# A change to a kernel

A Trainium2 kernel in raw Bass. Each change is traced through the code before it is run; then its result is given, and at the end why.

## The inputs

From the reference program:

~~~python
D_MODEL = 1024
BATCH = 1
SEQ = 256
DEPTH = 2
N_MIXERS = 2
NORM_EPS = 1e-6
GDN_K_HEADS = 8
GDN_V_HEADS = 16
GDN_HEAD_K = 128
GDN_HEAD_V = 128
GDN_CONV = 4
GDN_CHUNK = 64
GDN_QK = GDN_K_HEADS * GDN_HEAD_K
GDN_V = GDN_V_HEADS * GDN_HEAD_V
GDN_CONV_DIM = 2 * GDN_QK + GDN_V
GDN_PROJ = GDN_CONV_DIM + GDN_V + 2 * GDN_V_HEADS
SC_WIDTH = 2 * D_MODEL
SC_CONV = 3
SC_PROJ = 4 * SC_WIDTH
N_GDN_LAYERS = (DEPTH + 1) // 2
N_SC_LAYERS = DEPTH // 2
DEPTH_2 = 1
RET_HEADS = D_MODEL // 256
RET_QK_DIM = D_MODEL
RET_V_DIM = 2 * D_MODEL
RET_HEAD_QK = RET_QK_DIM // RET_HEADS
RET_HEAD_V = RET_V_DIM // RET_HEADS
RET_CHUNK = 128
ROPE_BASE = 10000.0
GN_EPS = 1e-5
CONV_DIM = D_MODEL
CONV_WIDTH = 31
LN_EPS = 1e-5
RMS_EPS = 1e-6
IN_SPLITS = (RET_QK_DIM, RET_QK_DIM, RET_V_DIM, RET_V_DIM, CONV_DIM, CONV_DIM, CONV_DIM, D_MODEL, D_MODEL)
IN_WIDTH = sum(IN_SPLITS)
_drawn_inputs = setup_inputs
def setup_inputs(seed=0):
    out = dict(first_inputs(seed))
    for name, value in second_inputs(seed + 1).items():
        if name != "x":
            out[name + "_2"] = value
    return out
def setup_inputs(seed=0):
    import zlib
    import numpy as np
    out = dict(_drawn_inputs(seed))
    spreads = {}
    factors = {'b_ada_2': 4.65,
     'pre_norm_g_2': 8.0,
     'conv_b_2': 23.637,
     'conv_ln_g_2': 8.0,
     'conv_ln_b_2': 42.948,
     'post_norm_g_2': 8.0}
    for name, (base, spread) in spreads.items():
        noise = np.random.default_rng([zlib.crc32(name.encode()), seed]).standard_normal(out[name].shape)
        drawn = base * np.exp(spread * noise) if base else spread * noise
        out[name] = __import__('jax').numpy.asarray(drawn.astype(out[name].dtype))
    for name, factor in factors.items():
        out[name] = (out[name] * factor).astype(out[name].dtype)
    return out
~~~

## The kernel

This version passes the check below. Parts that the changes do not touch are left out, as marked.

~~~python
import math
from contextlib import ExitStack
import numpy as np
import concourse.bass as bass
from concourse import mybir
F32 = mybir.dt.float32
F32R = mybir.dt.float32r
I32 = mybir.dt.int32
ACT = mybir.ActivationFunctionType
ALU = mybir.AluOpType
AX_X = mybir.AxisListType.X
P = 128
SEQ = 256
NT = SEQ // P
D = 1024
KT = D // P
KH2 = KT // 2
ROPE_BASE = 10000.0
RMS_EPS = 1e-6
NORM_EPS = 1e-5
VH, KH = 16, 8
# ... lines 22 to 28 left out
CW = 31
# ... lines 30 to 43 left out
CC = 256
RING = 4
PHASES = [("qkv", 16), ("z", 8), ("gdn_out", 8), ("sc_in", 32), ("sc_out", 8), ("glu", 8), ("qk", 8), ("v", 8),
# ... lines 47 to 50 left out
CW2 = 2 * CC
# ... lines 52 to 54 left out
COUNT = dict(PHASES)
# ... lines 56 to 60 left out
ADA = 3
# ... lines 62 to 80 left out
def build(nc, x_in, pre_norm_w, post_norm_w, gdn_w_in, gdn_conv_w, gdn_A_log, gdn_dt_bias, gdn_norm_w, gdn_w_out,
# ... lines 82 to 84 left out
    with ctx:
        def sem(name):
            return ctx.enter_context(nc.semaphore(name))
# ... lines 88 to 102 left out
        K = 1024
        o_raw = top[0]
        raw = [new(f"w_raw{s}", [P, KT, CC]) for s in range(RING)]
        w_hi = [new(f"w_hi{s}", [P, KH2, CC], F32R) for s in range(4)]
        w_lo = [new(f"w_lo{s}", [P, KH2, CC], F32R) for s in range(4)]
# ... lines 108 to 110 left out
        hT_hi, hT_lo = hT[:, :, 0, :], hT[:, :, 1, :]
# ... lines 112 to 115 left out
        ident, ones = const[:, C_ID, :], const[:, C_ONE, :]
# ... lines 117 to 120 left out
        bg = new("bg", [P, SEQ])
# ... lines 122 to 124 left out
        wdec = new("wdec", [P, VH])
        lnss, rk, epsq, lnr = (at(n, o_ada + 6 * K + 64 * s, [P, NT, KH]) for s, n in enumerate(("lnss", "rk", "epsq", "lnr")))
        ngk, nb = (at(n, o_ada + 6 * K + 256 + 128 * s, [P, NT, VH]) for s, n in enumerate(("ngk", "nb")))
        acols = new("acols", [P, 4])
        mod = new("mod", [P, 3 * KT])
        gain1, gain2 = new("gain1", [P, 2 * KT]), new("gain2", [P, KT])
        eps_r, eps_n = new("eps_r", [P, 1]), new("eps_n", [P, 1])
        warm = new("warm", [P, 3])
        ss, ms, part, rstd, yss = new("ss", [P, 4]), new("ms", [P, 4]), new("part", [P, 4]), new("rstd", [P, 4]), new("yss", [P, NT, D // CW2])
# ... lines 134 to 136 left out
        xn = at("xn", o_ar, [P, NT, D])
        hx = at("hx", o_ar + 8 * K, [P, KT, SEQ])
        junk = at("junk", o_ar + 8 * K, [P, NT, D])
        vecs = at("vecs", o_ada + 4 * K, [P, 4, P])
# ... lines 141 to 144 left out
        PT = at("PT", o_ar + 48 * K, [P, NT, VH, P])
# ... lines 146 to 151 left out
        LT = at("LT", o_yT, [P, NT, VH, P])
# ... lines 153 to 157 left out
        S = [qkvT[:, 0:VH, 0:P], S1[:, :, :]]
# ... lines 159 to 186 left out
        glu, rp1, rp2 = (at(n, o_t + 2 * s * K, [P, 2, SEQ]) for s, n in enumerate(("glu", "rp1", "rp2")))
        lnm = at("lnm", o_t + 7 * K, [P, 2, SEQ])
# ... lines 189 to 200 left out
        psum = ctx.enter_context(nc.psum_tensor("psum", [P, 8, 512], F32))
        def bank(b, inner=SEQ):
            return psum[:, b, :].rearrange("p (a n) -> p a n", n=inner)
        raw_ready = [sem(f"raw_ready{s}") for s in range(RING)]
        hi_ready, lo_ready = sem("hi_ready"), sem("lo_ready")
        half_done = sem("half_done")
        bank_free = sem("bank_free")
        ada_ready = [sem(f"ada_ready{s}") for s in range(ADA)]
        ada_used = sem("ada_used")
        x_loaded = [sem(f"x_loaded{t}") for t in range(NT)]
        vecs_loaded, small_loaded, ba_loaded, rope_loaded = (
            sem(n) for n in ("vecs_loaded", "small_loaded", "ba_loaded", "rope_loaded"))
        row_loaded, decay_loaded, cleared, padded = (
            sem(n) for n in ("row_loaded", "decay_loaded", "cleared", "padded"))
        small_turned, small_ready = sem("small_turned"), sem("small_ready")
        pre_ss, pre_rstd, xn_ready = sem("pre_ss"), sem("pre_rstd"), sem("xn_ready")
        turned, hx_ready, hhi_ready, h_ready = (
            sem(n) for n in ("turned", "hx_ready", "hhi_ready", "h_ready"))
        y_ready, post_rstd = sem("y_ready"), sem("post_rstd")
# ... lines 220 to 227 stand in the diff
        nbT_ready, blocks_out, turned_out, solve_loaded = (
            sem(n) for n in ("nbT_ready", "blocks_out", "turned_out", "solve_loaded"))
        tap0, tap_step, qkv_ready = sem("tap0"), sem("tap_step"), sem("qkv_ready")
# ... lines 231 to 233 left out
        bg_turned, bgt_ready, eg_ready = sem("bg_turned"), sem("bgt_ready"), sem("eg_ready")
        sq_ready, l2_sum, epsq_ready = sem("sq_ready"), sem("l2_sum"), sem("epsq_ready")
        v_turned, vb_ready, k_turned, ktok_ready = (
# ... lines 237 to 245 stand in the diff
        w6_done, z6_ready, s6_done, s6_ready = (
            sem(n) for n in ("w6_done", "z6_ready", "s6_done", "s6_ready"))
        kdec_ready, u_done, u_ready, o0_done, s1_done, s1_ready = (
# ... lines 249 to 256 left out
        mod_done, mod_ready, gain2_ready = sem("mod_done"), sem("mod_ready"), sem("gain2_ready")
# ... lines 258 to 263 left out
        ln_sum_step = sem("ln_sum_step")
        cv_step, mean_done, xc_ready, a2_ready, var_done, ln_step = (
            sem(n) for n in ("cv_step", "mean_done", "xc_ready", "a2_ready", "var_done", "ln_step"))
# ... lines 267 to 274 stand in the diff
        step_b = BS * P + BS
        step_h = NB * step_b
        l_dram = nc.dram_tensor("l_scratch", (NT * VH * step_h,), F32, kind="Internal").ap()
# ... lines 278 to 280 left out
        g_dram = nc.dram_tensor("g_scratch", (VH, SEQ), F32, kind="Internal").ap()
# ... lines 282 to 298 left out
        def _(sp):
# ... lines 300 to 303 left out
            def chunk(g, slot, src, wait=True):
                if wait:
                    sp.wait_ge(lo_ready, g * 2 - 2 * (RING - 1))
                o = raw[slot][:, :, :] if src.shape[-1] == CC else wide(raw[slot])
                sp.dma_start(o, src).then_inc(raw_ready[slot], 16)
            def phase(name, where, with_ada=False, start=0, of=cols):
                g0 = FIRST[name]
                def step(i):
                    for j in range(4):
                        w, r0, c = where(i, j)
                        g = i * 4 + (g0 + j)
                        chunk(g, j, of(w, r0, c))
                        if with_ada and j < ADA:
                            if not isinstance(i, int):
                                sp.wait_ge(ada_used, i * ADA + (j + 1))
                            sp.dma_start(ada[j][:, :], w_ada_2[0][bass.ds(i * P, P), j * D:(j + 1) * D]).then_inc(ada_ready[j], 16)
                if with_ada:
                    step(0)
                    start = 1
                if COUNT[name] // 4 - start > 1:
                    with sp.Fori(start, COUNT[name] // 4) as i:
                        step(i)
                else:
# ... lines 327 to 337 stand in the diff
            sp.dma_start(vecs[:, 0, :], gdn_conv_w[0].rearrange("j (n p) -> (j n) p", p=P)).then_inc(taps_loaded, 16)
            sp.dma_start(raw[0][:, KH2:KT, :], qkv_cols(0)[:, KH2:KT, :]).then_inc(raw_ready[0], 16)
            chunk(1, 1, qkv_cols(1), wait=False)
            chunk(2, 2, qkv_cols(2), wait=False)
            ba0 = GQKV + GV
            sp.wait_ge(padded, 1)
            sp.dma_start(ba_raw[:, :, 0:VH], cols(gdn_w_in[0], 0, ba0, VH)).then_inc(ba_loaded, 16)
            sp.dma_start(ba_raw[:, :, G_ROW:G_ROW + VH], cols(gdn_w_in[0], 0, ba0 + VH, VH)).then_inc(ba_loaded, 16)
            chunk(3, 3, qkv_cols(3), wait=False)
            for at_row, v in ((V_PRE2, pre_norm_g_2), (V_BADA, b_ada_2), (V_CB, conv_b_2),
                              (V_LG, conv_ln_g_2), (V_LB, conv_ln_b_2), (V_C, c_2)):
                n = v.shape[0] * v.shape[1] // P
                sp.dma_start(vecs[at_row:at_row + n, 1, :], v.rearrange("l (k p) -> (l k) p", p=P)).then_inc(vecs_loaded, 16)
            sp.dma_start(vecs[V_SC:P, 1, :], sc_conv_w[0].rearrange("j (n p) -> (j n) p", p=P)).then_inc(vecs_loaded, 16)
            sp.dma_start(vecs[:, 2, :], conv_w_2[0, 0:16].rearrange("j (n p) -> (j n) p", p=P)).then_inc(vecs_loaded, 16)
            sp.dma_start(vecs[0:120, 3, :], conv_w_2[0, 16:CW].rearrange("j (n p) -> (j n) p", p=P)).then_inc(vecs_loaded, 16)
            sp.dma_start(acols[G_ROW:G_ROW + VH, 0:1], gdn_A_log.rearrange("l h -> h l")).then_inc(small_loaded, 16)
# ... lines 355 to 445 left out
        def _(pe):
            def product(o, l_hi, l_lo, r_hi, r_lo, start, stop):
# ... lines 448 to 454 stand in the diff
                    s = j % 2 * 2 + h
                    pe.wait_ge(lo_ready, i * 8 + (2 * (g0 + j) + h + 1))
                    for m in range(2):
# ... lines 458 to 470 stand in the diff
                    pe.wait_ge(lo_ready, i * 8 + (2 * (g0 + j) + h + 1))
                    for m in range(2):
# ... lines 473 to 480 stand in the diff
            def wide_piece(g, h, m, b, a_hi, a_lo, k, start, stop):
                s, mine = g % 2 * 2 + h, slice(m * P, (m + 1) * P)
                for e in range(2):
                    ka = k + 2 * h + e
                    mm = product(psum[:, b + m, :], a_hi[:, ka, mine], a_lo[:, ka, mine], wide(w_hi[s])[:, e, :], wide(w_lo[s])[:, e, :],
                                 start and h == 0 and e == 0, stop and h == 1 and e == 1)
                return mm
            def wide_half(g, h, b, a_hi, a_lo, k, start, stop, operand=None):
                if operand is not None:
                    pe.wait_ge(operand[0], operand[1] + k // 2 + h + 1)
                pe.wait_ge(lo_ready, 2 * g + h + 1)
                for m in range(NT):
                    mm = wide_piece(g, h, m, b, a_hi, a_lo, k, start, stop)
                mm.then_inc(half_done, 1)
# ... lines 495 to 506 left out
            def wide_phase(name, a_hi, a_lo, operand=None, beside=None, upto=None):
                g0 = FIRST[name]
                for c in range(upto or COUNT[name]):
                    g = g0 + c
                    if name == "conv_out" and c % 2 == 0:
                        pe.wait_ge(bank_free, g0 + 2 * c)
                    elif c % 2 == 0:
                        pe.wait_ge(bank_free, g + 2)
# ... lines 515 to 519 left out
            def wide_deep(name, a_hi, a_lo, operand, start=0, beside=None):
                g0 = FIRST[name]
                for c in range(start, COUNT[name]):
                    if c % 4 == 0:
                        pe.wait_ge(bank_free, g0 + c // 2 + 2)
                    if c == COUNT[name] - 1 and beside is None:
                        wide_last(g0 + c, c // 4 * 2, a_hi, a_lo, c % 4 * KH2)
                        return
                    for h in range(2):
# ... lines 529 to 548 stand in the diff
            def keep_clock(times):
                for _ in range(times):
                    pe.matmul(bank(1, P)[:, 0:C_LOW + 1, :], ident, const[:, 0:C_LOW + 1, :], start=True, stop=True)
            def pre_norm(n, fill=(0, 0)):
                for t in range(NT):
                    keep_clock(fill[t])
                    for k in range(KT):
                        if k % KH2 == 0:
                            pe.wait_ge(xn_ready, (NT * n + t) * 2 + k // KH2 + 1)
# ... lines 558 to 566 stand in the diff
            def squares(n):
                pe.wait_ge(sq_ready, n + 1)
                for m in range(2):
# ... lines 570 to 587 left out
            def beside_qkv(c):
# ... lines 589 to 595 left out
                if c == 3:
# ... lines 597 to 600 left out
                    mm.then_inc(small_turned, 1)
                if c == 5:
                    pe.wait_ge(g_ready, NT)
                    for t in range(NT):
                        mm = pe.transpose(bank(6, P)[:, t, :], bg[:, t * P:(t + 1) * P], ident)
                    mm.then_inc(bg_turned, 1)
                    pe.matmul(psum[:, 6, SEQ:SEQ + VH], bg[:, P - 1:P].to_broadcast([P, P]), ident[:, G_ROW:G_ROW + VH], start=True,
                              stop=True).then_inc(bg_turned, 1)
                for n in KEYS.get(c, ()):
                    keys_by_queries(n // NT, n % NT)
# ... lines 611 to 617 stand in the diff
                    pe.wait_ge(lt_ready, NT * NPAIR)
                if c < 4:
                    squares(4 + c)
                if c == 0:
                    for n in range(2):
                        for a in range(HG):
                            mm = pe.transpose(bank(5 + n, P)[:, a, :], qkvT[:, KT + HG * n + a, 0:P], ident)
                        mm.then_inc(k_turned, 1)
                if 1 <= c < 5:
                    pe.wait_ge(qkv_ready, COUNT["qkv"])
# ... lines 628 to 735 left out
            for r in range(ROUNDS):
# ... lines 737 to 756 left out
                if r >= OUT_FROM:
                    c, h = (r - OUT_FROM) // 2, (r - OUT_FROM) % 2
                    wide_half(FIRST["gdn_out"] + c, h, 0, yT_hi, yT_lo, c * KH2, c == 0, False, (y_op_ready, 0))
            wide_deep("gdn_out", yT_hi, yT_lo, (y_op_ready, 0), start=(ROUNDS - OUT_FROM) // 2)
# ... lines 761 to 767 stand in the diff
            for q in range(P // BS):
                mm = pe.matmul(psum[q * BS:(q + 1) * BS, 0, 0:3 * KT], fold[:, :], mod_p[:, :, q], start=True, stop=True)
            mm.then_inc(mod_done, 1)
            pre_norm(2, (4, 0))
# ... lines 772 to 783 stand in the diff
                    pe.wait_ge(rp_step, 2 * RH)
                if c < RH:
                    b = psum[:, 4 + c, :]
                    for o, keys, queries in ((b[:, 0:SEQ], slice(0, P), slice(0, SEQ)), (b[:, SEQ:SEQ + P], slice(P, SEQ), slice(P, SEQ))):
# ... lines 788 to 857 left out
        def _(act):
            def split_hi(g0, i, j, h):
                if isinstance(i, int) and g0 + 4 * i + j >= CHUNKS:
                    return
                slot = j % RING
                if h == 0 and (g0, i, j) != (0, 0, 0):
                    act.wait_ge(raw_ready[slot], i * 16 + 16 * ((g0 + j) // RING + 1))
                act.wait_ge(half_done, i * 8 + (2 * (g0 + j) + h + 1))
                act.activation(w_hi[j % 2 * 2 + h][:, :, :], raw[slot][:, h * KH2:(h + 1) * KH2, :], ACT.Copy).then_inc(hi_ready, 1)
# ... lines 867 to 869 left out
            def chunks(name, each=None, unroll=False, ahead=0, held=0, upto=None):
                g0 = FIRST[name]
                def step(i):
                    for j in range(4 if upto is None else min(4, upto - 4 * i)):
                        if not unroll or ahead <= 4 * i + j < COUNT[name] - held:
                            split_ahead(g0, i, j)
                        elif held and 4 * i + j == COUNT[name] - 1:
                            split_hi(g0, i, j + 1, 1)
                        if j == 0 and name in HANDED and READ_BY[name] == "act":
                            act.wait_ge(bank_free, 4 + g0)
                        if each is not None:
                            each(i, j, i * 8 + (2 * (g0 + j) + 6))
# ... lines 882 to 886 left out
            def x_square(n, t, q):
                c = slice(q * CW2, (q + 1) * CW2)
                if n == 0:
                    act.wait_ge(x_loaded[t], 16)
                else:
                    act.wait_ge(x_ready, (NT * (n - 1) + t) * OUT_PIECES + q + 1)
                act.activation(junk[:, t, c], x[:, t, c], ACT.Square, scale=D ** -0.5, accum_out=ss[:, 2 * t + q:2 * t + q + 1]).then_inc(pre_ss, 1)
            def x_root(n, t):
# ... lines 895 to 918 stand in the diff
                if n == 0:
                    split_hi(0, 0, 1, 0)
            def y_square(n, b, block, t):
                return act.activation(junk[:, t, block * CW2:(block + 1) * CW2], psum[:, b + t, :], ACT.Square, scale=D ** -0.5,
                                      accum_out=yss[:, t, block:block + 1])
            def y_root(t):
                return act.activation(ms[:, 2 + t:3 + t], yss[:, t, 1:2], ACT.Sqrt, bias=part[:, 2 + t:3 + t]).then_inc(post_std, 1)
            def y_norm(n, name):
                mid, last = (COUNT[name] - 2 if n == 2 else COUNT[name] // 2 - 1), COUNT[name] - 1
                def each(i, j, done):
                    c = 4 * i + j
                    if c == mid:
                        act.wait_ge(half_done, done)
# ... lines 932 to 971 left out
            def exps(n):
# ... lines 973 to 977 left out
                for e in range(2):
                    two = PT[:, c, HG * p + 2 * e:HG * p + 2 * e + 2, :]
                    i = act.activation(two, two, ACT.Exp, scale=1.0 if n in FALLS_ORDER else -1.0, bias=lnr[:, c, 2 * p + e:2 * p + e + 1])
                i.then_inc(e_ready, 1)
            def keep_scores(n):
                act.wait_ge(kq_ready, n + 1)
                kq = psum[:, KEY_BANK[n], :].rearrange("p (e s n) -> p e s n", e=2, s=2)
                act.activation(kept[:, (n - LATE) // 2, (n - LATE) % 2, :, :], kq[:, :, 0, :], ACT.Copy).then_inc(e_ready, 1)
            def silu(c):
                act.wait_ge(bank_free, 4 + c + 1)
                act.activation(qkvT[:, 2 * QKV[c]:2 * QKV[c] + 2, :], cacc[c % 2][:, :, :], ACT.Silu).then_inc(qkv_ready, 1)
            def squares(n):
# ... lines 990 to 993 left out
                act.activation(sq[n % 2][:, :, :], qkvT[:, 2 * QKV[n]:2 * QKV[n] + 2, :], ACT.Square).then_inc(sq_ready, 1)
            act.activation(warm[:, 0:1], eps_r[:, :], ACT.Silu)
            for c in range(COUNT["qkv"]):
                split_hi(0, 0, c + 1, 1)
                if c == 6:
# ... lines 999 to 1005 stand in the diff
                    gate_exps()
                for n in EXPS.get(c, ()):
# ... lines 1008 to 1010 left out
                split_hi(0, 0, c + 2, 0)
                if c == 11:
                    act.wait_ge(small_turned, 4)
                    act.activation(nbT[:, :], psum[0:NT * VH, 6, 0:P], ACT.Copy).then_inc(nbT_ready, 1)
                if c == 3:
                    act.wait_ge(small_loaded, SMALL)
                    act.wait_ge(ba_done, 1)
                    act.wait_ge(cleared, 1)
                    act.activation(bg[0:VH, :], psum[0:VH, 6, 0:SEQ], ACT.Sigmoid).then_inc(beta_ready, 1)
# ... lines 1020 to 1135 left out
            def sc_each(i, j, done):
# ... lines 1137 to 1143 left out
                act.wait_ge(half_done, done)
                act.wait_ge(bank_free, i * 4 + (4 + g + j - 1))
                act.activation(sc_part[:, j % 2, :, :], psum[:, 2 * j:2 * j + 2, SEQ:2 * SEQ], ACT.Copy).then_inc(sc_act, 1)
                if j == 3:
                    act.wait_ge(bank_free, i * 4 + (4 + g + 4))
                    act.activation(sc_z[:, :, :], sc_zs[:, :, :], ACT.Silu).then_inc(sc_act, 1)
                    act.wait_ge(sc_step, i * 6 + 6)
                    act.activation(yT_hi[:, bass.ds(i * 2, 2), :], sc_yz[:, :, :], ACT.Copy).then_inc(yhi_ready, 1)
            chunks("sc_in", sc_each)
            halves = y_norm(1, "sc_out")
            def beside_sc_out(i, j, done):
                halves(i, j, done)
                if i == 1 and j == 0:
                    act.wait_ge(ang_step, ANGLE_STEPS)
# ... lines 1158 to 1164 stand in the diff
                    act.wait_ge(half_done, done)
                    act.activation((glu, rp1)[j // 2][:, :, :], bank(j), ACT.Sigmoid).then_inc(glu_ready, 1)
            chunks("glu", glu_each)
            chunks("qk")
            def tokens_out(dst, func):
                def each(i, j, done):
                    if j % 2:
                        act.wait_ge(half_done, done)
                        act.activation(dst[:, :, bass.ds(i * 1024 + j // 2 * CW2, CW2)], psum[:, j - 1:j + 1, :], func).then_inc(bank_free, 2)
                return each
            def channels_out(dst, func):
                def each(i, j, done):
                    act.wait_ge(half_done, done)
                    act.activation(dst[:, bass.ds(i * 8 + 2 * j, 2), :], bank(j), func).then_inc(bank_free, 1)
# ... lines 1179 to 1213 left out
            def layer_norm(i, j, done):
# ... lines 1215 to 1223 left out
                if c == 4:
                    for n in range(KT):
                        act.wait_ge(lns_ready, n // 2 + 1)
                        act.activation(cv[:, n, :], cv[:, n, :], ACT.Silu, scale=par[:, 1, V_LG + n:V_LG + n + 1],
                                       bias=par[:, 1, V_LB + n:V_LB + n + 1]).then_inc(lna_ready, 1)
# ... lines 1229 to 1250 left out
        def _(pool):
# ... lines 1252 to 1259 left out
            def mask(n):
                p, c = n // NT, n % NT
                mine = PT[:, c, HG * p:HG * (p + 1), :]
# ... lines 1263 to 1305 left out
        def _(dve):
            def part_lo(o, whole, hi):
                return dve.tensor_tensor(o, whole, hi.bitcast(F32), ALU.subtract)
            def split_lo(g0, i, j, h):
                if isinstance(i, int) and g0 + 4 * i + j >= CHUNKS:
                    return
                s = j % 2 * 2 + h
                dve.wait_ge(hi_ready, i * 8 + (2 * (g0 + j) + h + 1))
                part_lo(w_lo[s][:, :, :], raw[j % RING][:, h * KH2:(h + 1) * KH2, :], w_hi[s][:, :, :]).then_inc(lo_ready, 1)
            def chunks(name, each=None, unroll=False, before_last=None, ahead=0, held=0, upto=None, lead=None):
# ... lines 1316 to 1318 left out
                def step(i):
                    for j in range(4 if upto is None else min(4, upto - 4 * i)):
                        if not unroll or ahead <= 4 * i + j:
                            split_lo(g0, i, j + 1, 1)
                            if not held or 4 * i + j < COUNT[name] - 1:
                                split_lo(g0, i, j + 2, 0)
                        if j == 0 and name in HANDED and READ_BY[name] == "dve":
                            dve.wait_ge(bank_free, 4 + g0)
                        if each is not None:
                            each(i, j, i * 8 + (2 * (g0 + j) + 6))
# ... lines 1329 to 1337 left out
            def x_part(n, t):
                dve.wait_ge(pre_ss, (NT * n + t) * 2 + 1)
                dve.tensor_scalar(part[:, t:t + 1], ss[:, 2 * t:2 * t + 1], RMS_EPS, None, ALU.add).then_inc(pre_rstd, 1)
            def x_rstd(n, t):
                dve.wait_ge(pre_std, NT * n + t + 1)
                dve.reciprocal(rstd[:, t:t + 1], ms[:, t:t + 1]).then_inc(pre_rstd, 1)
            def normed(n, t):
                dve.wait_ge(pre_rstd, (NT * n + t) * 2 + 2)
                for q in range(2):
                    c = slice(q * CW2, (q + 1) * CW2)
# ... lines 1348 to 1358 stand in the diff
                        i = dve.tensor_scalar(hx[:, k, :], bank(4 + kp)[:, k % 2, :], gain(k), shift(k), ALU.mult, ALU.add)
                    i.then_inc(hx_ready, 1)
                for kp in range(KT // 2):
# ... lines 1362 to 1368 stand in the diff
                    else:
                        for k in (2 * kp, 2 * kp + 1):
                            i = dve.scalar_tensor_tensor(out=hT_lo[:, k, :], in0=bank(4 + kp)[:, k % 2, :], scalar=gain(k),
                                                         in1=hT_hi[:, k, :].bitcast(F32), op0=ALU.mult, op1=ALU.subtract)
                    i.then_inc(h_ready, 1)
                    if n == 0 and kp == KT // 4 - 1:
                        split_lo(0, 0, 0, 1)
                if n == 0:
                    between()
# ... lines 1378 to 1382 left out
            def x_next(n, t, scaled):
                dve.wait_ge(post_std, NT * n + t + 1)
                dve.reciprocal(rstd[:, 2 + t:3 + t], ms[:, 2 + t:3 + t]).then_inc(post_rstd, 1)
# ... lines 1386 to 1391 left out
            def y_norm(n, name, between=None):
                mid, last = (COUNT[name] - 2 if n == 2 else COUNT[name] // 2 - 1), COUNT[name] - 1
                g0 = FIRST[name]
                def each(i, j, done):
# ... lines 1396 to 1401 left out
                    if c == last:
# ... lines 1403 to 1415 left out
                        if n < 2:
                            x_rstd(n + 1, 1)
                            normed(n + 1, 1)
# ... lines 1419 to 1421 left out
            dve.memset(eps_r[:, :], RMS_EPS)
            dve.memset(eps_n[:, :], NORM_EPS)
# ... lines 1424 to 1432 stand in the diff
            pre_norm(0, lambda k: gain1[:, k:k + 1], between=between)
            split_lo(0, 0, 1, 0)
            dve.wait_ge(small_ready, 2)
            gr = slice(G_ROW, G_ROW + VH)
# ... lines 1437 to 1460 left out
            def products(n):
# ... lines 1462 to 1465 left out
                mine, theirs = (o[:, c, HG * p:HG * (p + 1), :].rearrange("p (e h) n -> p e h n", h=2) for o in (PT, LT))
# ... lines 1467 to 1472 left out
            def late_product(n):
# ... lines 1474 to 1476 left out
                mine = PT[:, c, HG * p:HG * (p + 1), :].rearrange("p (e h) n -> p e h n", h=2)
                q = kept[:, (n - LATE) // 2, (n - LATE) % 2, :, :].rearrange("p e (h n) -> p e h n", h=1).to_broadcast([P, 2, 2, P])
                dve.tensor_tensor(mine, mine, q, ALU.mult).then_inc(pt_ready, 1)
            for c in range(COUNT["qkv"]):
                if c == 6:
# ... lines 1482 to 1485 left out
                    dve.tensor_scalar(lnr[:, :, :], lnss[:, :, :], -0.5, None, ALU.mult).then_inc(ngk_ready, 1)
                    dve.wait_ge(ngk_ready, 1)
                    for t in range(NT):
                        i = dve.tensor_tensor(twos(ngk[:, t, :]), over(lnr[:, t, :], P, 2), twos(bgt[:, t, gr]), ALU.subtract)
# ... lines 1490 to 1496 stand in the diff
                split_lo(0, 0, c + 1, 1)
                for n in FALLS_V.get(c, ()):
                    falls(n)
                split_lo(0, 0, c + 2, 0)
                if c == 3:
                    dve.wait_ge(small_loaded, SMALL)
                    dve.wait_ge(ba_done, 1)
                    dve.tensor_scalar(gz[gr, :], psum[gr, 6, 0:SEQ], acols[gr, 1:2], None, ALU.add).then_inc(gate_v, 1)
# ... lines 1505 to 1507 left out
                    dve.scalar_tensor_tensor(out=gs[gr, :], in0=gz[gr, :], scalar=0.0, in1=gs[gr, :], op0=ALU.max, op1=ALU.add).then_inc(gate_v, 1)
# ... lines 1509 to 1528 left out
            def solve_op(j, second):
# ... lines 1530 to 1532 left out
                mine = outer[:, 0:n * m].rearrange("p (r c) -> p r c", c=m)
# ... lines 1534 to 1700 left out
            def modulation(n):
                before = ADA * (KT + 1) + 1 + 2 * n
# ... lines 1703 to 1746 left out
            def conv_op(pair, tap, e):
                n, step = 2 * pair + e, 2 * CW * pair + 2 * tap + e
# ... lines 1749 to 1828 left out
            def split_two(q):
                for kp in (2 * q, 2 * q + 1):
                    pair = slice(2 * kp, 2 * kp + 2)
                    dve.wait_ge(yhi_ready, 2 * KT + kp + 1)
                    part_lo(yT_lo[:, pair, :], bank(4 + kp % 4), yT_hi[:, pair, :]).then_inc(y_op_ready, 1)
# ... lines 1834 to 1840 left out
            def layer_norm(i, j, done):
                c = 4 * i + j
                if c == 0:
# ... lines 1844 to 1857 stand in the diff
                if c == 5:
                    for q, pair in enumerate(pairs):
                        dve.wait_ge(lna_ready, 2 * q + 2)
                        dve.tensor_tensor(cv[:, pair, :], cv[:, pair, :], zc[:, pair, :], ALU.mult).then_inc(lnz_ready, 1)
                if j == 3:
                    dve.wait_ge(half_done, done)
                    o = gab[:, :, i * CW2:(i + 1) * CW2]
                    dve.tensor_tensor(o, psum[:, 2 * i:2 * i + 2, :], o, ALU.mult).then_inc(bank_free, 4)
                if c == 6:
                    for q, pair in enumerate(pairs):
                        dve.wait_ge(chi_ready, q + 1)
                        part_lo(cT_lo[:, pair, :], cv[:, pair, :], cT_hi[:, pair, :]).then_inc(cop_ready, 1)
# ... lines 1870 to 1939 left out
~~~

## The check

Each version is built for the chip and then run in the instruction-level simulator with its race detector on. The run must end, and the outputs must be finite and agree with the reference within bounds. A version can fail by a data race, a semaphore race, a deadlock, NaN or inf, wrong values, a read of memory that it has not written, or a refusal by the build. The simulator fills memory that was never written with NaN and refuses most reads of bytes that still belong to an earlier tile.

## Change 1, to the kernel above

~~~diff
--- before.py
+++ after.py
@@ -220,8 +220,8 @@
         x_ready = sem("x_ready")
         out_done = sem("out_done")
         y_squared, first_done = sem("y_squared"), sem("first_done")
-        post_std, pre_std, ln_rstd, o_std, gn_std = (
-            sem(n) for n in ("post_std", "pre_std", "ln_rstd", "o_std", "gn_std"))
+        post_std, pre_std, o_std, gn_std = (
+            sem(n) for n in ("post_std", "pre_std", "o_std", "gn_std"))
         taps_loaded = sem("taps_loaded")
         ident_loaded, gain_loaded = sem("ident_loaded"), sem("gain_loaded")
         lnss_ready, ngk_ready, nb_ready = sem("lnss_ready"), sem("ngk_ready"), sem("nb_ready")
@@ -237,9 +237,9 @@
             sem(n) for n in ("v_turned", "vb_ready", "k_turned", "ktok_ready"))
         grow_loaded, kq_ready, fall_ready, e_ready, lt_ready, pt_ready, masked = (
             sem(n) for n in ("grow_loaded", "kq_ready", "fall_ready", "e_ready", "lt_ready", "pt_ready", "masked"))
-        wd_sub, filled = sem("wd_sub"), sem("filled")
+        filled = sem("filled")
         solve_step, tc_loaded = sem("solve_step"), sem("tc_loaded")
-        half_loaded = sem("half_loaded")
+        half_loaded, quarter_hi, quarter_lo = sem("half_loaded"), sem("quarter_hi"), sem("quarter_lo")
         s_loaded = [sem(f"s_loaded{c}") for c in range(NT)]
         w5_done, z5_ready, t5_done, t5_ready = (
             sem(n) for n in ("w5_done", "z5_ready", "t5_done", "t5_ready"))
@@ -267,8 +267,8 @@
         lna_ready, lns_ready, lnz_ready = sem("lna_ready"), sem("lns_ready"), sem("lnz_ready")
         chi_ready, cop_ready, mg_ready, mhi_ready, mop_ready = (
             sem(n) for n in ("chi_ready", "cop_ready", "mg_ready", "mhi_ready", "mop_ready"))
-        qs_done, o1_ready, gn_rec, ln_mean = (
-            sem(n) for n in ("qs_done", "o1_ready", "gn_rec", "ln_mean"))
+        qs_done, o1_ready, gn_rec, ln_scalars = (
+            sem(n) for n in ("qs_done", "o1_ready", "gn_rec", "ln_scalars"))
         mg_turned = sem("mg_turned")
         gate_diag, gate_row, row_mul = sem("gate_diag"), sem("gate_row"), sem("row_mul")
         block = ctx.enter_context(nc.Block())
@@ -327,11 +327,10 @@
                     step(start)
             def load_x(t):
                 sp.dma_start(x[:, t, :], x_in[0, t * P:(t + 1) * P, :]).then_inc(x_loaded[t], 16)
-            load_x(0)
+            for t in range(NT):
+                load_x(t)
             sp.dma_start(const[:, 0:2, :], masks[:, 0:2, :]).then_inc(ident_loaded, 16)
             sp.dma_start(vecs[V_PRE:V_PRE + 2 * KT, 1, :], pre_norm_w.rearrange("l (k p) -> (l k) p", p=P)).then_inc(gain_loaded, 16)
-            for t in range(1, NT):
-                load_x(t)
             def qkv_cols(c):
                 return cols(gdn_w_in[0], 0, QKV[c] * CC)
             sp.dma_start(raw[0][:, 0:KH2, :], qkv_cols(0)[:, 0:KH2, :]).then_inc(half_loaded, 16)
@@ -448,7 +447,31 @@
                 pe.matmul(o, l_hi, r_hi, start=start, stop=False, skip_group_check=True)
                 pe.matmul(o, l_hi, r_lo, start=False, stop=False, skip_group_check=True)
                 return pe.matmul(o, l_lo, r_hi, start=False, stop=stop, skip_group_check=True)
-            def chunk(i, g0, j, a_hi, a_lo, operand=None):
+            def first_chunk(g, n, o_hi, o_lo, apart):
+                pe.wait_ge(bank_free, g + 1)
+                for h in range(2):
+                    s = g % 2 * 2 + h
+                    if g == 0 and h == 0:
+                        pe.wait_ge(quarter_lo, 1)
+                    else:
+                        pe.wait_ge(lo_ready, 2 * g + h + 1)
+                    for k in range(h * KH2, (h + 1) * KH2):
+                        if g == 0 and k == 2:
+                            pe.wait_ge(lo_ready, 1)
+                        pe.wait_ge(hhi_ready, KT * n + k + 1)
+                        for m in range(2):
+                            mine = slice(m * P, (m + 1) * P)
+                            pe.matmul(o_hi[:, m, :], w_hi[s][:, k % KH2, mine], hT_hi[:, k, :], start=k == 0 and (m == 0 or apart), stop=False,
+                                      skip_group_check=True)
+                            pe.matmul(o_hi[:, m, :], w_lo[s][:, k % KH2, mine], hT_hi[:, k, :], start=False, stop=False, skip_group_check=True)
+                    for k in range(h * KH2, (h + 1) * KH2):
+                        if k % 2 == 0:
+                            pe.wait_ge(h_ready, KT // 2 * n + k // 2 + 1)
+                        for m in range(2):
+                            mine = slice(m * P, (m + 1) * P)
+                            mm = pe.matmul(o_lo[:, m, :], w_hi[s][:, k % KH2, mine], hT_lo[:, k, :], start=False, stop=k == KT - 1, skip_group_check=True)
+                    mm.then_inc(half_done, 1)
+            def chunk(i, g0, j, a_hi, a_lo):
                 o = bank(j)
                 pe.wait_ge(bank_free, i * 4 + (g0 + j + 1))
                 for h in range(2):
@@ -458,13 +481,10 @@
                         mine = slice(m * P, (m + 1) * P)
                         for k in range(KH2):
                             ka = h * KH2 + k
-                            if operand is not None and m == 0 and k % 2 == 0:
-                                ready, before = operand
-                                pe.wait_ge(ready, before + ka // 2 + 1)
                             mm = product(o[:, m, :], w_hi[s][:, k, mine], w_lo[s][:, k, mine], a_hi[:, ka, :], a_lo[:, ka, :],
                                          m == 0 and ka == 0, ka == KT - 1)
                     mm.then_inc(half_done, 1)
-            def chunk_apart(i, g0, j, operand=None):
+            def chunk_apart(i, g0, j):
                 pe.wait_ge(bank_free, i * 4 + (g0 + j + 1))
                 for h in range(2):
                     s = j % 2 * 2 + h
@@ -473,8 +493,6 @@
                         o, mine = psum[:, 2 * j + m, :], slice(m * P, (m + 1) * P)
                         for k in range(KH2):
                             ka = h * KH2 + k
-                            if operand is not None and m == 0 and k % 2 == 0:
-                                pe.wait_ge(operand[0], operand[1] + ka // 2 + 1)
                             pe.matmul(o, w_hi[s][:, k, mine], hT[:, ka, :, :], start=ka == 0, stop=False, skip_group_check=True)
                             mm = pe.matmul(o[:, 0:SEQ], w_lo[s][:, k, mine], hT_hi[:, ka, :], start=False, stop=ka == KT - 1, skip_group_check=True)
                     mm.then_inc(half_done, 1)
@@ -529,20 +547,26 @@
                         wide_half(g0 + c, h, c // 4 * 2, a_hi, a_lo, c % 4 * KH2, c % 4 == 0, c % 4 == 3, operand if c < 4 else None)
                     if beside is not None:
                         beside(c)
-            def phase(name, a_hi, a_lo, operand=None, beside=None):
+            def phase(name, a_hi, a_lo, beside=None, first=None):
                 g0 = FIRST[name]
                 if name in ("sc_in", "glu"):
                     pe.wait_ge(bank_free, 4 + g0)
                 def step(i):
                     for j in range(4):
-                        if name == "sc_in":
-                            chunk_apart(i, g0, j, operand if j == 0 else None)
+                        if isinstance(i, int) and i == 0 and j == 0 and first is not None:
+                            first_chunk(g0, *first)
+                        elif name == "sc_in":
+                            chunk_apart(i, g0, j)
                         else:
-                            chunk(i, g0, j, a_hi, a_lo, operand if j == 0 else None)
+                            chunk(i, g0, j, a_hi, a_lo)
                         if beside is not None:
                             beside(4 * i + j)
                 if beside is not None:
                     for i in range(COUNT[name] // 4):
+                        step(i)
+                elif first is not None:
+                    step(0)
+                    with pe.Fori(1, COUNT[name] // 4) as i:
                         step(i)
                 else:
                     loop(pe, COUNT[name] // 4, step)
@@ -558,9 +582,14 @@
                         mm = pe.transpose(bank(4 + k // 2, P)[:, k % 2 * NT + t, :], xn[:, t, k * P:(k + 1) * P], ident)
                         if t == NT - 1 and k % 2:
                             mm.then_inc(turned, 1)
+            def warm_up(times):
+                for _ in range(times):
+                    pe.matmul(psum[:, 1, 0:SEQ], bg[:, 0:P], bg[:, :], start=True, stop=True)
+            pe.wait_ge(cleared, 1)
+            warm_up(6)
             pe.wait_ge(ident_loaded, 16)
             pe.wait_ge(gain_loaded, 16)
-            pe.transpose(psum[:, 7, 0:2 * KT], vecs[0:2 * KT, 1, :], ident[0:2 * KT, 0:2 * KT]).then_inc(small_turned, 1)
+            pe.transpose(psum[:, 2, 0:2 * KT], vecs[0:2 * KT, 1, :], ident[0:2 * KT, 0:2 * KT]).then_inc(small_turned, 1)
             pre_norm(0)
             pe.wait_ge(taps_loaded, 16)
             pe.transpose(psum[:, 3, 0:P], vecs[:, 0, :], ident).then_inc(small_turned, 1)
@@ -611,7 +640,7 @@
                 if c == 10:
                     pe.wait_ge(nb_ready, 1)
                     pe.transpose(psum[0:NT * VH, 6, 0:P], nb[:, :, :].rearrange("p t n -> p (t n)"), ident).then_inc(small_turned, 1)
-            phase("qkv", hT_hi, hT_lo, operand=(h_ready, 0), beside=beside_qkv)
+            phase("qkv", hT_hi, hT_lo, beside=beside_qkv, first=(0, bank(0), bank(0), False))
             def beside_z(c):
                 if c == 0:
                     pe.wait_ge(pt_ready, LATE)
@@ -761,7 +790,7 @@
             pe.wait_ge(bank_free, 4 + FIRST["gdn_out"] + 4)
             pre_norm(1, (5, 0))
             keep_clock(1)
-            phase("sc_in", hT_hi, hT_lo, operand=(h_ready, KT // 2))
+            phase("sc_in", hT_hi, hT_lo, first=(1, psum[:, 0:2, 0:SEQ], psum[:, 0:2, SEQ:2 * SEQ], True))
             wide_deep("sc_out", yT_hi, yT_lo, (y_op_ready, KT))
             pe.wait_ge(ada_used, MOD_PARTS)
             pe.wait_ge(bank_free, 4 + FIRST["sc_out"] + 4)
@@ -772,12 +801,12 @@
             keep_clock(1)
             def gate_rows(c):
                 if c == 4:
-                    pe.wait_ge(hhi_ready, 3 * (KT // 2))
+                    pe.wait_ge(hhi_ready, 3 * KT)
                     pe.wait_ge(gate_diag, 1)
                     for k in range(KT):
                         mm = pe.matmul(bank(4 + k // 4, P)[:, k % 4, :], ones, gdiag[:, k, :], start=True, stop=True)
                     mm.then_inc(gate_row, 1)
-            phase("glu", hT_hi, hT_lo, operand=(h_ready, KT), beside=gate_rows)
+            phase("glu", hT_hi, hT_lo, beside=gate_rows, first=(2, bank(0), bank(0), False))
             phase("qk", hT_hi, hT_lo)
             def scores(c):
                 if c == 0:
@@ -895,24 +924,32 @@
                 act.wait_ge(pre_ss, (NT * n + t) * 2 + 2)
                 act.wait_ge(pre_rstd, (NT * n + t) * 2 + 1)
                 act.activation(ms[:, t:t + 1], ss[:, 2 * t + 1:2 * t + 2], ACT.Sqrt, bias=part[:, t:t + 1]).then_inc(pre_std, 1)
-            def pre_norm(n, gain=None):
+            def pre_norm(n, gain, shift=None):
                 if n == 0:
                     for t in range(NT):
-                        for q in range(2):
-                            x_square(n, t, q)
-                        x_root(n, t)
+                        act.wait_ge(x_loaded[t], 16)
+                        act.activation(junk[:, t, 0:CW2], x[:, t, 0:CW2], ACT.Square, scale=D ** -0.5, accum_out=ss[:, t:t + 1]).then_inc(pre_ss, 2)
+                        act.wait_ge(pre_ss, 2 * t + 2)
+                        act.wait_ge(pre_rstd, 2 * t + 1)
+                        act.activation(ms[:, t:t + 1], ss[:, t:t + 1], ACT.Sqrt, bias=part[:, t:t + 1]).then_inc(pre_std, 1)
+                    act.wait_ge(small_turned, 1)
+                    act.activation(gain1[:, :], psum[:, 2, 0:2 * KT], ACT.Copy).then_inc(small_ready, 1)
                     act.wait_ge(half_loaded, 16)
-                    split_hi(0, 0, 0, 0)
+                    act.wait_ge(half_done, 1)
+                    for q, done in ((0, quarter_hi), (1, hi_ready)):
+                        two = slice(2 * q, 2 * q + 2)
+                        act.activation(w_hi[0][:, two, :], raw[0][:, two, :], ACT.Copy).then_inc(done, 1)
                     act.wait_ge(small_ready, 1)
+                if n == 2:
+                    act.wait_ge(mod_ready, 1)
+                    act.wait_ge(gain2_ready, 1)
                 for kp in range(KT // 2):
-                    if n < 2:
-                        act.wait_ge(turned, KT // 2 * n + kp + 1)
-                        for k in range(2):
-                            i = act.activation(hT_hi[:, 2 * kp + k, :], bank(4 + kp)[:, k, :], ACT.Copy, scale=gain(2 * kp + k))
-                    else:
-                        act.wait_ge(hx_ready, kp + 1)
-                        i = act.activation(hT_hi[:, 2 * kp:2 * kp + 2, :], hx[:, 2 * kp:2 * kp + 2, :], ACT.Copy)
-                    i.then_inc(hhi_ready, 1)
+                    act.wait_ge(turned, KT // 2 * n + kp + 1)
+                    for k in (2 * kp, 2 * kp + 1):
+                        if shift is None:
+                            act.activation(hT_hi[:, k, :], bank(4 + kp)[:, k % 2, :], ACT.Copy, scale=gain(k)).then_inc(hhi_ready, 1)
+                        else:
+                            act.activation(hT_hi[:, k, :], bank(4 + kp)[:, k % 2, :], ACT.Identity, scale=gain(k), bias=shift(k)).then_inc(hhi_ready, 1)
                     if n == 0 and kp == KT // 4 - 1:
                         act.wait_ge(raw_ready[0], 16)
                         split_hi(0, 0, 0, 1)
@@ -999,7 +1036,7 @@
                     act.wait_ge(l2_sum, KT // 2)
                     act.activation(lnss[:, :, :].rearrange("p t n -> p (t n)"), psum[:, 7, 0:NT * KH], ACT.Ln, bias=eps_r[:, :]).then_inc(lnss_ready, 1)
                 if c == 7:
-                    act.wait_ge(wd_sub, 1)
+                    act.wait_ge(ngk_ready, 3)
                 for n in FALLS.get(c, ()):
                     falls(n)
                 if c == 8:
@@ -1158,7 +1195,7 @@
                     act.activation(trig[:, :, :], turn[:, :, :], ACT.Sin).then_inc(trig_ready, 1)
                     act.activation(warm[:, 0:1], eps_r[:, :], ACT.Sqrt)
             chunks("sc_out", beside_sc_out, unroll=True, held=1)
-            pre_norm(2)
+            pre_norm(2, lambda k: gain2[:, k:k + 1], lambda k: mod[:, k:k + 1])
             split_hi(FIRST["glu"], 0, 1, 0)
             def glu_each(i, j, done):
                 if j % 2 == 0:
@@ -1348,11 +1385,27 @@
                     dve.tensor_scalar(xn[:, t, c], x[:, t, c], rstd[:, t:t + 1], None, ALU.mult).then_inc(xn_ready, 1)
             def pre_norm(n, gain, shift=None, between=None):
                 if n == 0:
-                    for t in range(NT):
-                        x_part(n, t)
-                        x_rstd(n, t)
-                        normed(n, t)
-                    split_lo(0, 0, 0, 0)
+                    def part_first(t):
+                        dve.wait_ge(x_loaded[t], 16)
+                        dve.tensor_tensor_reduce(junk[:, t, CW2:D], x[:, t, CW2:D], x[:, t, CW2:D], 1.0 / D, RMS_EPS, ALU.mult, ALU.add,
+                                                 part[:, t:t + 1]).then_inc(pre_rstd, 1)
+                    def normed_half(t, q):
+                        dve.wait_ge(pre_rstd, 2 * t + 2)
+                        c = slice(q * CW2, (q + 1) * CW2)
+                        dve.tensor_scalar(xn[:, t, c], x[:, t, c], rstd[:, t:t + 1], None, ALU.mult).then_inc(xn_ready, 1)
+                    part_first(0)
+                    x_rstd(0, 0)
+                    normed_half(0, 0)
+                    part_first(1)
+                    normed_half(0, 1)
+                    x_rstd(0, 1)
+                    for q in range(2):
+                        normed_half(1, q)
+                    dve.wait_ge(quarter_hi, 1)
+                    part_lo(w_lo[0][:, 0:2, :], raw[0][:, 0:2, :], w_hi[0][:, 0:2, :]).then_inc(quarter_lo, 1)
+                    dve.wait_ge(hi_ready, 1)
+                    part_lo(w_lo[0][:, 2:KH2, :], raw[0][:, 2:KH2, :], w_hi[0][:, 2:KH2, :]).then_inc(lo_ready, 1)
+                    dve.wait_ge(small_ready, 1)
                 def shifted(kp):
                     dve.wait_ge(turned, KT // 2 * n + kp + 1)
                     for k in (2 * kp, 2 * kp + 1):
@@ -1362,7 +1415,7 @@
                     if shift is not None and kp % 2 == 0:
                         shifted(kp)
                         shifted(kp + 1)
-                    dve.wait_ge(hhi_ready, KT // 2 * n + kp + 1)
+                    dve.wait_ge(hhi_ready, KT * n + 2 * kp + 2)
                     if shift is not None:
                         pair = slice(2 * kp, 2 * kp + 2)
                         i = part_lo(hT_lo[:, pair, :], hx[:, pair, :], hT_hi[:, pair, :])
@@ -1424,9 +1477,6 @@
             dve.memset(bg[:, :], 0.0).then_inc(cleared, 1)
             dve.memset(gain2[:, 0:1], 0.0).then_inc(bank_free, 4)
             dve.memset(gain2[:, 1:2], 0.0).then_inc(half_done, 4)
-            dve.wait_ge(small_turned, 1)
-            dve.tensor_copy(gain1[:, :], psum[:, 7, 0:2 * KT]).then_inc(small_ready, 1)
-            dve.wait_ge(small_ready, 1)
             def between():
                 dve.wait_ge(small_turned, 2)
                 dve.tensor_copy(par[:, 0, :], psum[:, 3, 0:P]).then_inc(small_ready, 1)
@@ -1490,7 +1540,7 @@
                     i.then_inc(ngk_ready, 1)
                     dve.wait_ge(ngk_ready, 2)
                     dve.wait_ge(bg_turned, 2)
-                    dve.tensor_tensor(wdec[:, :], psum[:, 6, SEQ:SEQ + VH], ngk[:, 0, :], ALU.add).then_inc(wd_sub, 1)
+                    dve.tensor_tensor(wdec[:, :], psum[:, 6, SEQ:SEQ + VH], ngk[:, 0, :], ALU.add).then_inc(ngk_ready, 1)
                 if c == 2:
                     dve.wait_ge(ba_hi_ready, 1)
                     part_lo(ba_lo[:, :, :], ba_raw[:, :, :], ba_hi[:, :, :]).then_inc(ba_lo_ready, 1)
@@ -1844,14 +1894,14 @@
                     assert not conv_ops
                 if c == 1:
                     dve.wait_ge(mean_done, 1)
-                    dve.tensor_scalar(lnm[:, 0, :], psum[:, 6, 0:SEQ], 1.0 / D, None, ALU.mult).then_inc(ln_mean, 1)
-                    dve.wait_ge(ln_mean, 1)
+                    dve.tensor_scalar(lnm[:, 0, :], psum[:, 6, 0:SEQ], 1.0 / D, None, ALU.mult).then_inc(ln_scalars, 1)
+                    dve.wait_ge(ln_scalars, 1)
                     for pair in pairs:
                         dve.tensor_tensor(cv[:, pair, :], cv[:, pair, :], mean, ALU.subtract).then_inc(xc_ready, 1)
                 if c == 4:
                     dve.wait_ge(ln_step, 1)
-                    dve.reciprocal(lnm[:, 1, :], lnm[:, 1, :]).then_inc(ln_rstd, 1)
-                    dve.wait_ge(ln_rstd, 1)
+                    dve.reciprocal(lnm[:, 1, :], lnm[:, 1, :]).then_inc(ln_scalars, 1)
+                    dve.wait_ge(ln_scalars, 2)
                     dve.wait_ge(xc_ready, KT // 2)
                     for pair in pairs:
                         dve.tensor_tensor(cv[:, pair, :], cv[:, pair, :], inv, ALU.mult).then_inc(lns_ready, 1)
~~~

### Trace

1. The hunks in order.
 - Semaphores: `ln_rstd`, `wd_sub` and `ln_mean` go; `quarter_hi`, `quarter_lo` and `ln_scalars` come. The count is unchanged.
 - SP: both `load_x` calls come first, ahead of the ident and gain loads.
 - PE: `first_chunk` is new; `chunk` and `chunk_apart` lose `operand`; `phase` takes `first`; `warm_up` writes bank 1; the gain transpose moves from bank 7 to bank 2; `gate_rows` waits `3 * KT`.
 - ACT `pre_norm`: for n=0 it uses `ss[:, t]`, copies `gain1` and splits w_hi by quarters. `hhi_ready` rises per k. For n=2 it reads PSUM banks 4 to 7 instead of `hx`.
 - ACT c==7 waits `ngk_ready` 3.
 - DVE `pre_norm`: for n=0 it uses `tensor_tensor_reduce` and halves of `xn`; the `hhi_ready` threshold changes; the `gain1` copy goes.
 - DVE: `wdec` increments `ngk_ready`; the layer norm uses `ln_scalars` 1 and 2.

2. SP order. The loads use separate semaphores (`x_loaded[t]`, `ident_loaded`, `gain_loaded`), each 16, so reordering issue changes no count. Closed.

3. n=0 statistics. `pre_rstd` is raised by DVE only: part_first(0) gives 1, x_rstd(0,0) gives 2, part_first(1) gives 3, x_rstd(0,1) gives 4. ACT waits `2 * t + 1`, which is 1 and then 3; `normed_half` waits 2 and then 4. ACT raises `pre_ss` by 2 per t, ending at 4 as before, so n=1's threshold `(NT * n + t) * 2 + 1` = 5 still fits. Does DVE's `junk[:, t, CW2:D]` meet ACT's `junk[:, t, 0:CW2]`? The halves are disjoint. The value is sum/D of one half plus (sum/D + eps) of the other. The reduce's operands are fp32 in SBUF. Closed.

4. First weights. ACT copies k 0:2 into `w_hi[0]` raising `quarter_hi`, then 2:4 raising `hi_ready` to 1. DVE waits each, then raises `quarter_lo` and `lo_ready` to 1. PE waits `quarter_lo` 1 for k=0 and 1, and `lo_ready` 1 at k=2. The second half waits `lo_ready` 2. ACT's `half_done` 1 is met by the preset 4. No cycle appears: ACT needs `half_loaded`, and DVE reaches the quarters after all `xn`. Closed.

5. `gain1`. PE transposes into bank 2 and raises `small_turned` to 1; ACT copies and raises `small_ready` to 1, then waits 1 itself before using the gain as a scale. DVE waits 1 too, and `between` raises it next, after that wait, so 2 can only follow 1. Can chunk 2 write bank 2 while ACT still reads? PE needs `hhi_ready` for chunk 0, which ACT raises after the copy, and ACT is strict FIFO. Closed.

6. `warm_up` reads `bg` after `cleared` 1 and writes bank 1. ACT's later write of `bg` waits `ba_done`, whose incrementing line is left out. Bank 1 is next written by PE itself. The printed lines show no conflict.

7. `first_chunk` accumulation. With `apart` False, bank 0 has `start` only at k=0, m=0; m=1's columns find their bits clear and overwrite, as the Trainium skill's PSUM page states for a flagless matmul after `first_mm`. With `apart` True, banks 0 and 1 each get one start, and columns 256:512 then overwrite first. `half_done` rises once per h, as before. Closed.

8. `hhi_ready` counts. Each norm now adds 8. DVE waits `KT * n + 2 * kp + 2`: n=0 gives 2,4,6,8; n=2 gives 18 to 24. PE waits `KT * n + k + 1`, 17 to 24 for n=2. `gate_rows` waits 24. These agree.

9. `ngk_ready`: the two earlier increments give 1 and 2, `wdec` gives 3, and ACT waits 3. `ln_scalars`: 1 for the mean and 2 for the reciprocal, both by DVE in order. Closed.

10. n=2, the `hx` data. DVE `shifted(kp)` runs `dve.tensor_scalar(hx[:, k, :], bank(4 + kp)...)` and `i.then_inc(hx_ready, 1)`. It then waits `hhi_ready, KT * n + 2 * kp + 2` and runs `part_lo(hT_lo[:, pair, :], hx[:, pair, :], ...)`. What orders the read of `hx` after its write? Before, ACT waited `hx_ready, kp + 1` ahead of raising `hhi_ready`, so the wait on `hhi_ready` carried the write's completion. Now ACT waits `mod_ready`, `gain2_ready` and `turned` only, and reads the bank. Nothing waits on `hx_ready` in the printed path. At kp=0: writes k=0,1 then k=2,3, then a read of k=0,1 with `hhi_ready` 18, which ACT can reach with no DVE write finished. At kp=1 the read of k=2,3 follows with `hhi_ready` 20. The Trainium skill's VectorE page says the DRAIN does not make a same-engine read-after-write safe and that AWS's compiler treats one as needing a semaphore. The code waits in such places elsewhere, for example `dve.wait_ge(ngk_ready, 1)` after its own increment. The access is unordered.

11. n=2, banks 4 to 7. Does another access overlap DVE's read of `bank(4 + kp)`? ACT now reads `bank(4 + kp)[:, k % 2, :]` with `ACT.Identity`, after the same `turned` value `KT // 2 * 2 + kp + 1` that releases DVE. Neither waits for the other before its read: for kp=0 both are released at `turned` 9. All partitions are covered, so bank and quadrant coincide. The PSUM page says ScalarE read with VectorE read of one bank and quadrant raises `PSUM_COLLISION`, disjoint columns included. For n=0 and 1 the DVE read follows `hhi_ready`, so only n=2 has this.

12. Weighing. Counts balance and no wait is left without its increments, so a hang is unlikely. In the third norm, `hx` is read by DVE with no wait on its writes, on every schedule, and ACT and DVE read banks 4 to 7 unordered. Both are races on memory that the detector is expected to report before values matter. The forecast is a data race.

Verdict before the run: it fails with a data race (chance of passing: 8 in 100).

### Result

The version failed with a data race.

~~~text
PsumBankConflict: PSUM bank conflict (core 0): Activation READ(psum) and the earlier DVE READ(psum) both use PSUM bank 4, partitions 0-31, and nothing orders them: the earlier instruction is DVE instruction #658 and engine Activation is only synchronized with DVE instructions through #655.
Prior Instruction I-7925 : DVE TensorScalarPtr out=[dt.float32@hx_104_set+256:[[2048, 128], [1, 256]]] in=[dt.float32@psum_set+2304:[[4096, 128], [1, 256]], dt.float32@gain2_87_set+1:[[8, 128], [1, 1]], dt.float32@mod_85_set+1:[[24, 128], [1, 1]]] op0=AluOpType.mult reverse0=False op1=AluOpType.add reverse1=False apply_transpose=False is_tensor_scalar_addr=False is_scalar_tensor_tensor=False is_tensor_tensor_scan=False negate_second_output=False  update:S[hx_ready]++1
Current Instruction I-6296 : ACT Activation wait:S[turned]>=9 out=[dt.float32r@hT_62_set:[[4096, 128], [1, 256]]] in=[dt.float32@psum_set+2048:[[4096, 128], [1, 256]], dt.float32@mod_85_set:[[24, 128], [1, 1]], dt.float32@gain2_87_set:[[8, 128], [1, 1]], 0] func=ActivationFunctionType.Identity  update:S[hhi_ready]++1
~~~

## Trying a fix

Steps 10 and 11 found this. DVE #658 is the k=1 `hx` write of `shifted(0)`, reading bank 4; ACT's k=0 Identity read is released by the same `turned` 9 and is ordered only through DVE #655. The repair must order both bank reads and cover the `hx` read, keeping ACT first.

~~~diff
--- before.py
+++ after.py
@@ -1408,5 +1408,5 @@
                     dve.wait_ge(small_ready, 1)
                 def shifted(kp):
-                    dve.wait_ge(turned, KT // 2 * n + kp + 1)
+                    dve.wait_ge(hhi_ready, KT * n + 2 * kp + 2)
                     for k in (2 * kp, 2 * kp + 1):
                         i = dve.tensor_scalar(hx[:, k, :], bank(4 + kp)[:, k % 2, :], gain(k), shift(k), ALU.mult, ALU.add)
@@ -1419,4 +1419,5 @@
                     if shift is not None:
                         pair = slice(2 * kp, 2 * kp + 2)
+                        dve.wait_ge(hx_ready, kp + 1)
                         i = part_lo(hT_lo[:, pair, :], hx[:, pair, :], hT_hi[:, pair, :])
                     else:
~~~

DVE now reads a bank only after ACT's second read of it, at `hhi_ready` 18 to 24, and reads `hx` after `hx_ready` 1 to 4. ACT waits on neither, so no cycle forms. `gate_rows` writes banks 4 and 5 after `hhi_ready` 24, which no longer covers DVE's reads, but the first glu chunk has waited `h_ready` 12, which does. Left-out users of `mod_ready` and later glu lines are the remaining risk. Chance of passing: 85 in 100.

The patched version passed the check.

The run confirms the patch as a whole; the patched version was not run on a chip, and neither hunk was tested alone. It is a cure: both bank reads and the `hx` read are now ordered by waits. It gives up DVE's reading a bank alongside or ahead of ACT. Because `shifted(kp + 1)` still precedes the split of pair kp, the first `part_lo` also waits for `hhi_ready` 20, where 18 would serve.

## Why change 1 failed

The rule is in the message and the Trainium skill's PSUM page: ScalarE and VectorE may not touch one bank and quadrant at the same time, reads included.

In the kernel before the change, ACT waited `hx_ready, kp + 1` and read `hx` in SBUF, so in the third norm DVE alone read these banks. The same wait made each rise of `hhi_ready` come after DVE's writes of that pair of `hx`.

A chip could return wrong data wherever the two reads overlap in time: the PSUM page measured this read pair raising `PSUM_COLLISION`, with wrong data mostly returned, at disjoint columns too.

The trace in hindsight. Step 11 decided it: it named the two engines' reads of banks 4 to 7, both released by the same `turned` count, which is 9 for the reported bank 4.

Step 10's second fault, DVE reading `hx` with no wait on its own writes, was not the one reported; whether the detector would report it by itself was not run. The patched version has a wait there, `dve.wait_ge(hx_ready, kp + 1)`, for all four pairs.

Step 6 rested on left-out lines for what raises `ba_done`; the patched version keeps `warm_up`, and the check accepted it.

To carry over. When a change makes a second engine read a PSUM bank directly in place of a staged SBUF copy, check that its reads are ordered against every other engine's reads and writes in the same bank and 32-partition quadrant, and list what the dropped wait on the copy had also ordered.
